# A change to a kernel

A Trainium2 kernel in Tile for eight cores. Each change is traced through the code before it is run; then its result is given, and at the end why.

## The inputs

From the reference program:

~~~python
D_MODEL = 2048
BATCH = 1
SEQ = 512
DEPTH = 1
N_META = 16
POOL_WINDOWS = (2, 4, 8, 16)
N_POOL_GROUPS = 4
POOL_GROUP_DIM = D_MODEL // 8
POOL_WIDTH = N_POOL_GROUPS * POOL_GROUP_DIM
N_FOURIER_GROUPS = 4
FOURIER_GROUP_DIM = D_MODEL // 8
FOURIER_WIDTH = N_FOURIER_GROUPS * FOURIER_GROUP_DIM
N_BRANCHES = 2
IN_WIDTH = POOL_WIDTH + FOURIER_WIDTH + N_BRANCHES * D_MODEL
N_EXPERT_GROUPS = 4
EXPERTS_PER_GROUP = 8
N_EXPERTS = N_EXPERT_GROUPS * EXPERTS_PER_GROUP
TOP_K = 2
D_EXPERT = D_MODEL // 4
MOE_BLOCK = 128
DEEPNORM_ALPHA = (2.0 * DEPTH) ** 0.25
DEEPNORM_BETA = (8.0 * DEPTH) ** -0.25
LN_EPS = 1e-5
kernel_name = "hybrid_pool_fourier_hmoe_encoder"
_drawn_inputs = setup_float32
def setup_float32(seed: int = 0) -> dict:
    key = jax.random.key(0)
    ks = jax.random.split(key, 24)
    f32 = jnp.float32
    D = D_MODEL
    nrm = lambda k, shape, scale: jax.random.normal(k, shape, f32) * scale
    return {
        "x": nrm(ks[0], (BATCH, SEQ, D), 1.0),
        "meta_tokens": nrm(ks[1], (N_META, D), 1.0),
        "in_ln_g": 1.0 + nrm(ks[2], (D,), 0.02),
        "in_ln_b": nrm(ks[3], (D,), 0.02),
        "w_in": nrm(ks[4], (DEPTH, D, IN_WIDTH), D ** -0.5),
        "b_gate": nrm(ks[5], (DEPTH, N_BRANCHES * D), 0.02),
        "w_pool_group": nrm(ks[6], (DEPTH, N_POOL_GROUPS, POOL_GROUP_DIM, POOL_GROUP_DIM), POOL_GROUP_DIM ** -0.5),
        "pool_scale": 1.0 + nrm(ks[7], (DEPTH, POOL_WIDTH), 0.02),
        "w_branch_pool": nrm(ks[8], (DEPTH, POOL_WIDTH, D), DEEPNORM_BETA * POOL_WIDTH ** -0.5),
        "w_branch_fourier": nrm(ks[9], (DEPTH, FOURIER_WIDTH, D), DEEPNORM_BETA * FOURIER_WIDTH ** -0.5),
        "w_out": nrm(ks[10], (DEPTH, D, D), DEEPNORM_BETA * D ** -0.5),
        "ln1_g": 1.0 + nrm(ks[11], (DEPTH, D), 0.02),
        "ln1_b": nrm(ks[12], (DEPTH, D), 0.02),
        "w_router_group": nrm(ks[13], (DEPTH, D, N_EXPERT_GROUPS), D ** -0.5),
        "b_router_group": nrm(ks[14], (DEPTH, N_EXPERT_GROUPS), 0.01),
        "w_router_expert": nrm(ks[15], (DEPTH, D, N_EXPERTS), D ** -0.5),
        "b_router_expert": nrm(ks[16], (DEPTH, N_EXPERTS), 0.01),
        "w_gate": nrm(ks[17], (DEPTH, N_EXPERTS, D, D_EXPERT), D ** -0.5),
        "w_up": nrm(ks[18], (DEPTH, N_EXPERTS, D, D_EXPERT), D ** -0.5),
        "w_down": nrm(ks[19], (DEPTH, N_EXPERTS, D_EXPERT, D), DEEPNORM_BETA * D_EXPERT ** -0.5),
        "ln2_g": 1.0 + nrm(ks[20], (DEPTH, D), 0.02),
        "ln2_b": nrm(ks[21], (DEPTH, D), 0.02),
    }
def setup_float32(seed=0):
    import zlib
    import numpy as np
    out = dict(_drawn_inputs(seed))
    spreads = {}
    factors = {'b_gate': 8.0,
     'pool_scale': 23.589,
     'b_router_group': 8.0,
     'b_router_expert': 8.0,
     'ln2_g': 8.268,
     'ln2_b': 7.953,
     'in_ln_b': 2.848}
    for name, (base, spread) in spreads.items():
        noise = np.random.default_rng([zlib.crc32(name.encode()), seed]).standard_normal(out[name].shape)
        drawn = base * np.exp(spread * noise) if base else spread * noise
        out[name] = __import__('jax').numpy.asarray(drawn.astype(out[name].dtype))
    for name, factor in factors.items():
        out[name] = (out[name] * factor).astype(out[name].dtype)
    return out
def setup_inputs():
    return {k: jnp.asarray(v).astype(jnp.bfloat16) for k, v in setup_float32(0).items()}
~~~

## The kernel

This version passes the check below. Parts that the changes do not touch are left out, as marked.

~~~python
import numpy as np
import ml_dtypes
import concourse.bass as bass
from concourse import mybir
from concourse.libnrt import PhysicalAddress, crosses_d2d, dma_engine_bitmask_d2d, dma_engine_bitmask_pcie, logical_to_physical_core_id
ALL = ("core_a", "core_b", "hbm")
BF = mybir.dt.bfloat16
F32 = mybir.dt.float32
AF = mybir.ActivationFunctionType
ALU = mybir.AluOpType
AX = mybir.AxisListType
SYNC = mybir.DependencyInfo(mybir.DependencyClass.Sync, mybir.DependencyReason.DATA)
L, T, D = 528, 512, 2048
ALPHA = 2.0 ** 0.25
EPS = 1e-5
S = 64
RCAP = 32
CH = [(0, 512), (512, 512), (1024, 512), (1536, 256), (1792, 256)]
RB = [(0, 512), (512, 256), (768, 256)]
BIG = 1e30
GROUPS = [list(range(8))]
def input_shard_spec():
    return {
        "x": (None, ALL, None),
        "meta_tokens": (ALL, None),
        "w_pool_group": (None, ("core_b", "hbm"), None, None),
        "pool_scale": (None, ("core_b", "hbm")),
        "w_branch_pool": (None, None, ALL),
        "w_branch_fourier": (None, None, ALL),
        "w_out": (None, None, ALL),
    }
def _bf(a):
    return np.ascontiguousarray(np.asarray(a, dtype=np.float32)).astype(ml_dtypes.bfloat16)
def _mix_constants():
    pos = np.concatenate([16 + np.arange(T), np.arange(16)])
    outp = 16 + np.arange(T).reshape(8, 4, 16).transpose(1, 0, 2).reshape(T)
    a = np.zeros((8, L, 2, T), np.float64)
    for g, win in enumerate((2, 4, 8, 16)):
        lo = np.clip(outp - win // 2, 0, L - 1)
        hi = np.clip(outp + win // 2 - 1, 0, L - 1)
        inside = (pos[:, None] >= lo[None]) & (pos[:, None] <= hi[None])
        a[g, :, 0] = inside / (hi - lo + 1)[None] - (pos[:, None] == outp[None])
    ph = 2 * np.pi * ((pos[:, None] * outp[None]) % L) / L
    full = a[:, :512, 0].reshape(8, 4, 128, 4, 8, 16)
    band = np.zeros((8, 128, 4, 160))
    for t in range(4):
        band[:, :, t, 0:128] = full[:, t, :, :, 2 * t:2 * t + 2].reshape(8, 128, 128)
        if t > 0:
            band[:, :, t, 128:144] = full[:, t, :, 3, 2 * t - 1]
        if t < 3:
            band[:, :, t, 144:160] = full[:, t, :, 0, 2 * t + 2]
    a[4:, :, 0] = np.cos(ph)
    a[4:, :, 1] = -np.sin(ph)
    a = np.concatenate([a[:, 512::2], a[:, 513::2]], axis=1)
    return _bf(a), _bf(band)
def kernel(tc, ins, outs):
    nc = tc.nc
    PS = bass.MemoryType.PSUM
    out = outs[0]
    a_np, b_np = _mix_constants()
    a_dram = nc.inline_tensor(a_np, name="mixa")
    b_dram = nc.inline_tensor(b_np, name="mixb")
    own = np.zeros((8, 128, 32), np.float32)
    for r in range(8):
        for i in range(16):
            own[r, r * 16 + i, 2 * i:2 * i + 2] = 1
    rows8 = np.zeros((8, 4, 128))
    for q in range(4):
        for h in range(2):
            rows8[2 * q + h, q, h::2] = 1
    r4_dram = nc.inline_tensor(_bf(rows8.reshape(8, 512)), name="rows8")
    tie = -2e-6 * np.concatenate([np.arange(4), np.tile(np.arange(8), 4)])
    cf = np.zeros((8, 128, 75), np.float32)
    cf[:, :, 0:36] = tie
    cf[:4, :, 36] = 1
    cf[4:, :, 37] = 1 / (16 * np.sqrt(L))
    cf[4:, :, 73] = -2 * 3.141592 / 256
    cf[4:, :, 74] = 2 * 3.141592 / 256
    cf[:, :, 38:70] = own
    cf[4:, :, 71] = -2 * 3.141592 / L
    cf[4:, :, 72] = np.pi / 2
    cf[:, :, 70] = 16 * (np.arange(128) // 16)
    cf_dram = nc.inline_tensor(cf, name="cf32")
    pid = nc.sync.partition_id()
    pidv = nc.vector.partition_id()
    pidg = nc.gpsimd.partition_id()
    pool = tc.alloc_tile_pool(name="sb", bufs=1)
    ps = tc.alloc_tile_pool(name="ps", bufs=5, space=PS)
    def sb(shape, dt, name, **kw):
        return pool.tile(shape, dt, name=name, **kw)
    def bank(dt=F32, name="bank"):
        return ps.tile([128, 512] if dt == F32 else [128, 1024], dt, name=name, tag="bank")
    def rows(n):
        return ins[n].rearrange("o (r c) -> (o r) c", c=128) if len(ins[n].shape) == 2 else ins[n].rearrange("(r c) -> r c", c=128)
    with tc.manual_schedule():
        _body(nc, tc, ins, out, pool, ps, sb, bank, rows, pid, pidv, pidg, cf_dram, r4_dram, a_dram, b_dram)
    ps.release()
    pool.release()
def _body(nc, tc, ins, out, pool, ps, sb, bank, rows, pid, pidv, pidg, cf_dram, r4_dram, a_dram, b_dram):
# ... lines 100 to 107 left out
    nc.scalar.activation(scr1[:], one1[:], AF.Sin)
    nc.sync.dma_start(out=xo[0:64, 0:1024], in_=ins["x"][0][:, 0:1024])
    nc.scalar.dma_start(out=xo[0:64, 1024:2048], in_=ins["x"][0][:, 1024:2048])
    nc.gpsimd.dma_start(out=xo[64:66], in_=ins["meta_tokens"][:, :])
# ... lines 112 to 119 left out
    wb, wo = wbo[:, 0], wbo[:, 1]
    nc.sync.dma_start(out=wb[:, 0:8], in_=ins["w_branch_pool"][0].rearrange("(k p) n -> p k n", p=128))
    def marker(name):
        mk = sb([128, 1], F32, name)
        return nc.gpsimd.memset(mk[:], 0.0)
    def after(d, ev):
        if ev is not None:
            tc.add_manual_dep(d.ins, ev.ins.name, SYNC, reason="pace the loads")
    wp = sb([128, 16, 256], BF, "wp", tag="z4")
    wir = ins["w_in"][0].rearrange("(k p) n -> p k n", p=128)
    nc.sync.dma_start(out=wp[:], in_=wir[:, :, bass.ds(pid * 256, 256)])
    wmix = sb([128, 2, 2, 256], BF, "wmix", tag="s2")
    wpg = sb([128, 2, 256], BF, "wpg")
    nc.sync.dma_start(out=wpg[:], in_=ins["w_pool_group"][0, 0].rearrange("(c p) n -> p c n", p=128))
    band = sb([128, 4, 160], BF, "band")
    am = sb([128, 5, 2, 512], BF, "am", tag="z5")
    nc.gpsimd.memset(am[:, 4], 0.0)
    wg = sb([128, 16, 2, 256], BF, "wg", tag="z3")
    cft = sb([128, 75], F32, "cft")
    tieb, mkt, selo, row0, turn, quarter = cft[:, 0:36], cft[:, 36:38], cft[:, 38:70], cft[:, 70:71], cft[:, 71:72], cft[:, 72:73]
    cbt = sb([128, 1280], BF, "cbt")
    trit, onest, iota, btri, bones = cbt[:, 0:128], cbt[:, 128:256], cbt[:, 256:320], cbt[:, 768:896], cbt[:, 896:1024]
    iota256, alt = cbt[:, 256:512], cbt[:, 1024:1280]
    pick = cbt[:, 512:768].rearrange("p (r m) -> p r m", r=8)
    rows8 = sb([8, 4, 128], BF, "rows8")
# ... lines 145 to 149 left out
    def select(o, i, pattern, op, base, cm):
        nc.gpsimd.affine_select(out=o, in_=i, pattern=pattern, compare_op=op, fill=0.0, base=base, channel_multiplier=cm)
    def constants():
        nc.gpsimd.memset(alt, 1.0)
        nc.gpsimd.memset(alt.rearrange("p (n two) -> p two n", two=2)[:, 1], -1.0)
        nc.gpsimd.memset(onest, 1.0)
        nc.gpsimd.memset(partner, 1.0)
        nc.gpsimd.tensor_copy(own_row, ident)
        nc.gpsimd.memset(cbt[:, 512:768], 1.0)
        nc.gpsimd.iota(iota256, [[1, 256]], base=0, channel_multiplier=0, allow_small_or_imprecise_dtypes=True)
        select(trit, onest, [[1, 128]], ALU.is_gt, 0, -1)
        select(bones, onest, [[-16, 8], [0, 16]], ALU.is_ge, 0, 1)
        select(bones, bones, [[16, 8], [0, 16]], ALU.is_ge, 15, -1)
        select(btri, bones, [[1, 128]], ALU.is_gt, 0, -1)
        select(partner, partner, [[-2, 64], [0, 2]], ALU.is_ge, 0, 1)
        select(partner, partner, [[2, 64], [0, 2]], ALU.is_ge, 1, -1)
        nc.gpsimd.tensor_tensor(partner, partner, own_row, ALU.subtract)
        for q in range(2):
            select(pick[:, 4 * q:4 * q + 4], pick[:, 4 * q:4 * q + 4], [[-32, 4], [-1, 32]], ALU.is_equal, q - 128 * q, 2)
    ang = sb([128, 2, 4, 512], F32, "ang", tag="z1")
    opos = sb([128, 512], F32, "opos", tag="q3")
    ipos = sb([128, 4], F32, "ipos")
    ipl = sb([128, 4], F32, "ipl")
    ipc = sb([128, 1], F32, "ipc")
    angc = sb([128, 2, 256], F32, "angc", tag="gb1")
    nc.gpsimd.iota(ipc[:], [[1, 1]], base=0, channel_multiplier=1, allow_small_or_imprecise_dtypes=True)
    nc.gpsimd.iota(opos[:], [[16, 4], [64, 8], [1, 16]], base=16, channel_multiplier=0, allow_small_or_imprecise_dtypes=True)
    nc.gpsimd.iota(ipos[:], [[128, 4]], base=16, channel_multiplier=1, allow_small_or_imprecise_dtypes=True)
    def token_mix():
        nc.vector.tensor_scalar(ipl[:], ipos[:], 1.0 / L, None, ALU.mult)
        for t in range(4):
            nc.vector.tensor_scalar(ang[:, 0, t], opos[:], ipl[:, t:t + 1], 12582912.0, ALU.mult, ALU.add)
        nc.vector.tensor_scalar(ang[:, 0], ang[:, 0], -12582912.0, -float(L), ALU.add, ALU.mult)
        for t in range(4):
            nc.vector.scalar_tensor_tensor(ang[:, 1, t], opos[:], ipos[:, t:t + 1], ang[:, 0, t], ALU.mult, ALU.add)
        nc.scalar.activation(am[:, 0:4, 1], ang[:, 1], AF.Sin, scale=turn)
        nc.vector.scalar_tensor_tensor(ang[:, 0], ang[:, 1], -1.0, ang[:, 1], ALU.mult, ALU.max)
        nc.scalar.activation(am[:, 0:4, 0], ang[:, 0], AF.Sin, bias=quarter, scale=turn)
        nc.vector.tensor_scalar(ipl[:, 0:1], ipc[:], 1.0 / 256, None, ALU.mult)
        nc.vector.tensor_scalar(angc[:, 0], iota256, ipl[:, 0:1], 12582912.0, ALU.mult, ALU.add)
        nc.vector.tensor_scalar(angc[:, 0], angc[:, 0], -12582912.0, -256.0, ALU.add, ALU.mult)
        nc.vector.scalar_tensor_tensor(angc[:, 1], iota256, ipc[:], angc[:, 0], ALU.mult, ALU.add)
        nc.vector.scalar_tensor_tensor(angc[:, 0], angc[:, 1], -1.0, angc[:, 1], ALU.mult, ALU.max)
        nc.scalar.activation(wmix[:, 0, 0], angc[:, 0], AF.Sin, bias=quarter, scale=cft[:, 73:74])
        nc.scalar.activation(wmix[:, 0, 1], angc[:, 1], AF.Sin, scale=cft[:, 74:75])
        nc.gpsimd.tensor_tensor(wmix[:, 1], wmix[:, 0], alt.unsqueeze(1).broadcast_to([128, 2, 256]), ALU.mult)
        nc.scalar.activation(scr1[:], one1[:], AF.Tanh)
        for t in range(4):
            av = am[:, t, 0].rearrange("p (t r i) -> p t r i", t=4, r=8)
            parts = [(av[:, :, 2 * t:2 * t + 2], band[:, t, 0:128].rearrange("p (t r i) -> p t r i", t=4, r=2))]
            if t > 0:
                parts.append((av[:, 3, 2 * t - 1], band[:, t, 128:144]))
            if t < 3:
                parts.append((av[:, 0, 2 * t + 2], band[:, t, 144:160]))
            for dst, src in parts:
                nc.vector.tensor_tensor(dst, dst, src, ALU.add)
    nc.scalar.dma_start(out=cft[:], in_=cf_dram[bass.ds(pida, 1)].rearrange("o p c -> (o p) c"))
    nc.scalar.dma_start(out=wre[:], in_=ins["w_router_expert"][0].rearrange("(p k) n -> p (k n)", k=16))
    def gate_weights(b, k0, k1, ev):
        after(nc.sync.dma_start(out=wg[:, k0:k1, b], in_=wir[:, k0:k1, bass.ds(pid * 256 + 2048 * (b + 1), 256)]), ev)
    def loads_1(ev):
        gate_weights(0, 3, 16, ev)
        for q in range(4):
            after(nc.sync.dma_start(out=am[32 * q:32 * q + 8, 4], in_=a_dram[bass.ds(pid, 1), 8 * (q % 2):8 + 8 * (q % 2)].rearrange("o p w n -> p (o w) n")), ev)
        gate_weights(1, 0, 16, ev)
        after(nc.sync.dma_start(out=prow2[0:2], in_=rows("b_gate")[bass.ds(pid * 2, 2)]), ev)
        after(nc.sync.dma_start(out=prow2[2:4], in_=rows("b_gate")[bass.ds(pid * 2 + 16, 2)]), ev)
        after(nc.sync.dma_start(out=prow2[4:6], in_=rows("pool_scale")), ev)
        after(nc.sync.dma_start(out=prow2[6:8], in_=rows("ln1_g")[bass.ds(pid * 2, 2)]), ev)
        after(nc.sync.dma_start(out=prow2[8:10], in_=rows("ln1_b")[bass.ds(pid * 2, 2)]), ev)
        after(nc.sync.dma_start(out=wb[:, 8:16], in_=ins["w_branch_fourier"][0].rearrange("(k p) n -> p k n", p=128)), ev)
        feed(ev, 6)
    def loads_2(ev):
        after(nc.sync.dma_start(out=rows8[:].rearrange("k q p -> k (q p)"), in_=r4_dram[:, :]), ev)
        for q, n in enumerate(("ln1_g", "ln1_b", "ln2_g", "ln2_b")):
            after(nc.sync.dma_start(out=lnr[2 * q:2 * q + 2], in_=ins[n].rearrange("o (h c) -> (o h) c", h=2)), ev)
        after(nc.sync.dma_start(out=wo, in_=ins["w_out"][0].rearrange("(k p) n -> p k n", p=128)), ev)
        feed(ev, 1)
    tiles, arrived = {}, set()
    plan = []
    for nme, e, tag in [("w_gate", 0, "W0"), ("w_up", 0, "W1"), ("w_gate", 1, "W2"), ("w_up", 1, "z1"), ("w_down", 0, "z9"),
                        ("w_down", 1, "z8"), ("w_gate", 2, "z2"), ("w_up", 2, "z3"), ("w_gate", 3, "W0"), ("w_up", 3, "W1")]:
        plan += [(nme, e, tag, i) for i in range(4)]
    for i in range(len(CH) + 1):
        plan += [("w_down", 2, "W2", i), ("w_down", 3, "z1", i)]
    def chunk_stream():
        for nme, e, tag, i in plan:
            down = nme == "w_down"
            if (nme, e) not in tiles:
                tiles[nme, e] = pool.tile([128, 4, D] if down else [128, 16, 512], BF, name=f"{nme}{e}", tag=tag)
            tl = tiles[nme, e]
            src = ins[nme][0, bass.ds(pid * 4 + e, 1)].rearrange("o (k p) n -> p (o k) n", p=128)
            if down:
                c0, w = CH[min(i, len(CH) - 1)] if e >= 2 else (i * 512, 512)
                kf = slice(2 * (i - 4), 2 * (i - 3)) if e >= 2 and i >= 4 else slice(0, 4)
                sl = (slice(None), kf, slice(c0, c0 + w))
            else:
                sl = (slice(None), slice(4 * i, 4 * i + 4))
            d = nc.sync.dma_start(out=tl[sl], in_=src[sl])
            arrived.add((nme, e, i))
            yield d
    stream = chunk_stream()
    def feed(ev=None, n=1):
        for _ in range(n):
            d = next(stream, None)
            if d is not None:
                after(d, ev)
    def need(nme, e, i=3):
        while (nme, e, i) not in arrived:
            feed()
        return tiles[nme, e]
    def keep_warm(n, ev=None):
        warm = bank(F32, "p_warm")
        for _ in range(n):
            mm = nc.tensor.matmul(warm[:], lhsT=ident, rhs=ident.unsqueeze(1).broadcast_to([128, 4, 128]), start=True, stop=True)
            after(mm, ev)
    pt = sb([128, 32], F32, "pt")
    ing, inb = pt[:, 0:16], pt[:, 16:32]
    u = sb([128, 5, 256], BF, "u", tag="t2b")
    upm = ps.tile([128, 512], F32, name="p_upm", tag="rs", bufs=3)
    nc.vector.memset(upm[:, 0:256], 0.0)
    st = sb([128, 4, 6], F32, "st")
    mv = sb([128, 2], F32, "mv")
    ve = sb([128, 1], F32, "ve")
    rst = sb([128, 1], F32, "rst")
    for c in range(4):
        nc.vector.bn_stats(st[:66, c], xo[:66, c * 512:(c + 1) * 512])
    nc.vector.bn_aggr(mv[:66], st[:66])
    nc.vector.tensor_scalar(ve[:66], mv[:66, 1:2], EPS, None, ALU.add)
    nc.gpsimd.tensor_tensor(rst[:66], ve[:66], mhalf[:66, 0:1], ALU.pow)
    tp = bank(BF, "p_tp")
    nc.tensor.transpose(tp[:, 0:32], prow[:], ident[0:32, 0:32])
    nc.vector.tensor_copy(pt[:], tp[:, 0:32])
    hs = sb([128, 2, 8, 66], BF, "hs", tag="t2a")
    hT = sb([128, 2, 8, 8, 66], BF, "hT", tag="z2")
    with tc.collective(replica_groups=GROUPS, shared_outs=[hT[:, 0], hT[:, 1]], sems=2) as cc:
        inc = []
        for h in range(2):
            xn = nc.vector.tensor_scalar(xo[:66, h * 1024:(h + 1) * 1024], xo[:66, h * 1024:(h + 1) * 1024], mv[:66, 0:1], rst[:66], ALU.subtract, ALU.mult)
        after(nc.sync.dma_start(out=band[:], in_=b_dram[bass.ds(pid, 1)].rearrange("o p t n -> p (o t) n")), xn)
        gate_weights(0, 0, 3, xn)
        for h in range(2):
            tb = [bank(BF, "p_tb") for _ in range(2)]
            for kk in range(8):
                k = 8 * h + kk
                nc.tensor.transpose(tb[kk % 2][:, kk * 128:kk * 128 + 66], xo[:66, k * 128:(k + 1) * 128], ident[0:66, 0:66])
            for kk in range(8):
                k = 8 * h + kk
                src = tb[kk % 2][:, kk * 128:kk * 128 + 66]
                if kk % 2 == 1:
                    nc.scalar.activation(hs[:, h, kk], src, AF.Identity, bias=inb[:, k:k + 1], scale=ing[:, k:k + 1])
                else:
                    nc.vector.tensor_scalar(hs[:, h, kk], src, ing[:, k:k + 1], inb[:, k:k + 1], ALU.mult, ALU.add)
            inc.append(cc.remote_dma_broadcast_einops(hT[:, h], hs[:, h], remote_sem=cc.sems[h], repeat="R p k i -> S p R k i"))
        keep_warm(11)
        loads_1(marker("mk1"))
        constants()
        token_mix()
        for h in range(2):
            cc.wait_inc(cc.sems[h], inc[h], acquire=[hT[:, h]])
    up = [bank(F32, "p_up") for _ in range(4)]
    for h in range(2):
        for t in range(4):
            for kk in range(8):
                for i in range(2):
                    nc.tensor.matmul(up[t][64 * i:64 * i + 64, 0:256], lhsT=hT[:, h, 2 * t + i, kk, 0:64], rhs=wp[:, 8 * h + kk], start=h == 0 and kk == 0, stop=h == 1 and kk == 7)
        for kk in range(8):
            for j in range(2):
                q = 64 * (kk % 2) + 32 * j
                nc.tensor.matmul(upm[q:q + 8, 0:256], lhsT=hT[:, h, :, kk, 64 + j], rhs=wp[:, 8 * h + kk], start=h == 0 and kk < 2, stop=h == 1 and kk >= 6)
    for t in range(4):
        if t % 2 == 0:
            nc.vector.tensor_copy(u[:, t], up[t][:, 0:256])
        else:
            nc.scalar.copy(u[:, t], up[t][:, 0:256])
    nc.vector.tensor_copy(u[:, 4], upm[:, 0:256])
    w1 = sb([128, 2, 256], BF, "w1", tag="t2c")
    for c in range(2):
        nc.vector.scalar_tensor_tensor(w1[:, c], wpg[:, c], mkt[:, 0:1], wmix[:, c, 0], ALU.mult, ALU.add)
    vv = sb([128, 2, 2, 512], BF, "vv", tag="q5")
    for c in range(2):
        for w in range(2):
            vp = bank(F32, "p_vp")
            for t in range(5):
                nc.tensor.matmul(vp[:], lhsT=u[:, t, c * 128:(c + 1) * 128], rhs=am[:, t, w], start=t == 0, stop=t == 4)
            if w == 0:
                nc.vector.tensor_copy(vv[:, c, w], vp[:])
            else:
                nc.scalar.copy(vv[:, c, w], vp[:])
    tp2 = bank(BF, "p_tp2")
    nc.tensor.transpose(tp2[:, 0:10], prow2[:], ident[0:10, 0:10])
    pt2 = sb([128, 10], F32, "pt2")
    nc.vector.tensor_copy(pt2[:], tp2[:, 0:10])
    psc = sb([128, 2], F32, "psc")
    nc.vector.tensor_scalar(psc[:], pt2[:, 4:6], mkt[:, 0:1], mkt[:, 1:2], ALU.mult, ALU.add)
    hbg = sb([128, 4], F32, "hbg")
    nc.vector.tensor_scalar(hbg[:], pt2[:, 0:4], 0.5, None, ALU.mult)
    zf = sb([128, 2, 512], BF, "zf", tag="t2a")
    for m in range(2):
        zp = bank(F32, "p_zp")
        n = 0
        for c in range(2):
            for w in range(2):
                nc.tensor.matmul(zp[:], lhsT=(wmix[:, c, 1] if w else w1[:, c])[:, m * 128:(m + 1) * 128], rhs=vv[:, c, w], start=n == 0, stop=n == 3)
                n += 1
        nc.vector.tensor_scalar(zf[:, m], zp[:], psc[:, m:m + 1], None, ALU.mult)
    wrg = sb([128, 64], BF, "wrg")
    wro = sb([128, 2, 36], BF, "wro")
    l1f = sb([128, 2, 16], BF, "l1f")
    brt = sb([128, 36], BF, "brt")
    zall = sb([128, 8, 2, 512], BF, "zall", tag="z1")
    lnr = sb([8, D // 2], BF, "lnr", tag="q5")
    with tc.collective(replica_groups=GROUPS, shared_outs=[zall[:]], sems=1) as cc:
        inc = cc.remote_dma_broadcast_einops(zall[:], zf[:], remote_sem=cc.sems[0], repeat="R p m t -> S p R m t")
        loads_2(marker("mk2"))
        nc.gpsimd.dma_start(out=wro[:, :, 0:4], in_=ins["w_router_group"][0, bass.ds(pidg * 256, 256)].rearrange("(m p) n -> p m n", p=128))
        nc.gpsimd.dma_start(out=wro[:, :, 4:36], in_=ins["w_router_expert"][0, bass.ds(pidg * 256, 256)].rearrange("(m p) n -> p m n", p=128))
        nc.gpsimd.dma_start(out=wrg[:], in_=ins["w_router_group"][0].rearrange("(p k) n -> p (k n)", k=16))
        nc.gpsimd.dma_start(out=l1f[:, 0], in_=ins["ln1_g"][0].rearrange("(p k) -> p k", k=16))
        nc.gpsimd.dma_start(out=l1f[:, 1], in_=ins["ln1_b"][0].rearrange("(p k) -> p k", k=16))
        nc.gpsimd.dma_start(out=brt[:, 0:4], in_=ins["b_router_group"][0:1, :].broadcast_to([128, 4]))
        nc.gpsimd.dma_start(out=brt[:, 4:36], in_=ins["b_router_expert"][0:1, :].broadcast_to([128, 32]))
        cc.wait_inc(cc.sems[0], inc, acquire=[zall[:]])
    thy = sb([128, 8, 512], F32, "thy", tag="z9")
# ... lines 374 to 376 left out
    for m in range(2):
        for b in range(2):
            gp = bank(F32, "p_gp")
            for k in range(16):
                mm = nc.tensor.matmul(gp[:], lhsT=wg[:, k, b, m * 128:(m + 1) * 128], rhs=hT[:, k // 8, :, k % 8, 0:64].rearrange("p r (t i) -> p t r i", t=4), start=k == 0, stop=k == 15)
                n += 1
                if 46 <= n < 60 and n % 6 == 4:
                    feed(mm)
            nc.scalar.activation(th[:, b, m], gp[:], AF.Tanh, bias=hbg[:, 2 * b + m:2 * b + m + 1], scale=0.5)
    hown = sb([128, 2, 512], F32, "hown", tag="q4")
    for m in range(2):
        nc.vector.tensor_scalar(hown[:, m].rearrange("p (t r i) -> p r t i", t=4, r=8), hT[:, bass.ds(pidv // 4, 1), :, bass.ds(pidv % 4 * 2 + m, 1), 0:64].rearrange("p a r b (t i) -> p (a r b) t i", t=4), ALPHA, None, ALU.mult)
    gb = sb([128, 2, 36], F32, "gb")
    tmpr = sb([128, 2, 16, 36], F32, "tmpr", tag="q3")
    for q in range(2):
        nc.vector.tensor_tensor(tmpr[:, q, :, 0:4], wrg[:].rearrange("p (k n) -> p k n", k=16), l1f[:, q].unsqueeze(2).broadcast_to([128, 16, 4]), ALU.mult)
        nc.vector.tensor_tensor(tmpr[:, q, :, 4:36], wre[:].rearrange("p (k n) -> p k n", k=16), l1f[:, q].unsqueeze(2).broadcast_to([128, 16, 32]), ALU.mult)
        nc.vector.tensor_reduce(gb[:, q], tmpr[:, q].rearrange("p k n -> p n k"), op=ALU.add, axis=AX.X)
    gw = sb([128, 2, 36], F32, "gw")
    gwh = sb([128, 2, 37], BF, "gwh")
# ... lines 397 to 401 left out
    def router_weights():
        gps = bank(F32, "p_gps")
        nc.tensor.matmul(gps[:, 0:72], lhsT=onef[:], rhs=gb[:].rearrange("p q n -> p (q n)"), start=True, stop=True)
        nc.vector.tensor_scalar(gt[:], gps[:, 0:36], 1.0 / D, None, ALU.mult)
        nc.vector.tensor_tensor(bt[:], gps[:, 36:72], brt[:], ALU.add)
        nc.vector.tensor_tensor(bt[:], bt[:], tieb, ALU.add)
        for m in range(2):
            nc.vector.scalar_tensor_tensor(gw[:, m], wro[:, m], pt2[:, 6 + m:7 + m], gt[:], ALU.mult, ALU.subtract)
        nc.vector.tensor_copy(gwh[:, :, 0:36], gw[:])
        nc.vector.tensor_tensor(gwl[:, :, 0:36], gw[:], gwh[:, :, 0:36], ALU.subtract)
# ... lines 412 to 416 left out
    with tc.collective(replica_groups=GROUPS, shared_outs=[mallt[:, m, h] for m in range(2) for h in range(2)] + [rall[:], vown[:], xs[:, 0], xs[:, 1]], sems=8) as cc:
        for m in range(2):
            for th_ in range(2):
# ... lines 420 to 429 left out
                feed(marker(f"mk3{m}{th_}"), (1, 1, 1, 3)[2 * m + th_])
                if m == 0 and th_ == 1:
                    router_weights()
        for q in range(4):
# ... lines 434 to 437 left out
        for m in range(2):
            for th_ in range(2):
                tok = slice(th_ * 256, th_ * 256 + 256)
                for mo in range(2):
                    for r in range(8):
                        nc.tensor.matmul(op[mo][th_][:, 0:256], lhsT=wo[:, 2 * r + m, mo * 128:(mo + 1) * 128], rhs=mallt[:, m, th_, r], start=m == 0 and r == 0, stop=m == 1 and r == 7)
                    if m == 1:
                        nc.vector.scalar_tensor_tensor(vT[:, mo, tok], op[mo][th_][:, 0:256], 0.5, hown[:, mo, tok], ALU.mult, ALU.add)
# ... lines 446 to 472 left out
        def ln_rows(qs):
            for q in qs:
                for c in range(2):
                    lp = bank(F32, "p_lp")
                    nc.tensor.matmul(lp[:], lhsT=rows8[:, q], rhs=lnr[:, c * 512:(c + 1) * 512], start=True, stop=True)
                    nc.scalar.activation((gb1 if q < 2 else gb2)[:, q % 2, c * 512:(c + 1) * 512], lp[:], AF.Copy, scale=ALPHA if q == 1 else 1.0)
        ln_rows(range(4))
        rv = rall[:, :, 0:148].rearrange("p r (t n) -> p t n r", t=4)
        sq4 = sb([128, 2, 4], F32, "sq4")
        nc.vector.tensor_reduce(sq4[:, 0], rv[:, :, 36], op=ALU.add, axis=AX.X)
        nc.vector.tensor_reduce(sq4[:, 1], rall[:, :, 148:152].rearrange("p r t -> p t r"), op=ALU.add, axis=AX.X)
        st2 = sb([128, 2, 4, 1], F32, "st2")
        mu, rstd = st2[:, 0], st2[:, 1]
        nc.vector.tensor_scalar(mu, sq4[:, 0].unsqueeze(2), 1.0 / D, None, ALU.mult)
        mu2 = sb([128, 4, 1], F32, "mu2")
        var = sb([128, 4, 1], F32, "var")
        nc.vector.tensor_tensor(mu2[:], mu, mu, ALU.mult)
        nc.vector.tensor_scalar(var[:], sq4[:, 1].unsqueeze(2), 1.0 / D, EPS, ALU.mult, ALU.add)
        keep_warm(9, nc.vector.tensor_tensor(var[:], var[:], mu2[:], ALU.subtract))
        nc.gpsimd.tensor_tensor(rstd, var[:], mhalf[:].unsqueeze(2), ALU.pow)
        rt = sb([128, 4, 36], F32, "rt")
        nc.vector.tensor_reduce(rt[:], rv[:, :, 0:36], op=ALU.add, axis=AX.X)
        lg = sb([128, 4, 36], F32, "lg")
        nc.vector.tensor_tensor(lg[:], rt[:], rstd.broadcast_to([128, 4, 36]), ALU.mult)
        nc.vector.tensor_tensor(lg[:], lg[:], bt[:].unsqueeze(1).broadcast_to([128, 4, 36]), ALU.add)
        gl = lg[:, :, 0:4]
        el = lg[:, :, 4:36]
        gm = sb([128, 4, 1], F32, "gm")
        nc.vector.tensor_reduce(gm[:], gl, op=ALU.max, axis=AX.X)
        gd = sb([128, 4, 4], F32, "gd")
        nc.vector.tensor_tensor(gd[:], gl, gm[:].broadcast_to([128, 4, 4]), ALU.subtract)
        neg = sb([128, 4, 4], F32, "neg")
        nc.vector.tensor_scalar(neg[:], gd[:], 0.0, -BIG, ALU.is_lt, ALU.mult)
        ml = sb([128, 4, 32], F32, "ml")
        nc.vector.tensor_tensor(ml[:].rearrange("p t (g e) -> p t g e", g=4), el.rearrange("p t (g e) -> p t g e", g=4), neg[:].unsqueeze(3).broadcast_to([128, 4, 4, 8]), ALU.add)
        top = sb([128, 4, 8], F32, "top")
        for t in range(4):
            nc.vector.max(top[:, t], ml[:, t])
        m1, m2 = top[:, :, 0:1], top[:, :, 1:2]
        mb32 = sb([128, 4, 32], BF, "mb32")
        nc.vector.tensor_tensor(mb32[:], ml[:], m2.broadcast_to([128, 4, 32]), ALU.is_ge)
        cp = bank(F32, "p_cp")
        nc.tensor.matmul(cp[:, 0:128], lhsT=trit, rhs=mb32[:].rearrange("p t e -> p (t e)"), start=True, stop=False)
        for t in range(3):
            nc.tensor.matmul(cp[:, 32 * t + 32:128].rearrange("p (t e) -> p t e", e=32), lhsT=onest, rhs=mb32[:, t:t + 1].broadcast_to([128, 3 - t, 32]), start=False, stop=t == 2)
        st3 = sb([128, 2, 4, 1], F32, "st3")
        nc.gpsimd.tensor_copy(st3[:, 0], rstd)
# ... lines 520 to 527 left out
        for c, vop in enumerate(vops):
            for t in range(4):
                for jj in range(2):
                    for h in range(2):
                        nc.tensor.matmul(vop[32 * t:32 * t + 32, jj * 256:(jj + 1) * 256], lhsT=pick[:, 4 * h + 2 * c + jj], rhs=vown[:, t], start=jj == 0 and h == 0, stop=jj == 1 and h == 1)
        rG = sb([128, 4, 4], F32, "rG")
        nG = sb([128, 4, 4], F32, "nG")
        nc.vector.scalar_tensor_tensor(rG[:], gd[:], 0.0, rstd.broadcast_to([128, 4, 4]), ALU.is_ge, ALU.mult)
        nc.vector.scalar_tensor_tensor(nG[:], rG[:], -1.0, mu.broadcast_to([128, 4, 4]), ALU.mult, ALU.mult)
        vg = sb([128, 4, 4, 256], BF, "vg", tag="z5")
        off = sb([128, 128], F32, "off")
        slot32 = sb([128, 4, 32], F32, "slot32")
        slotg = sb([128, 4, 8], BF, "slotg")
        Q = sb([128, 4, 8, S], BF, "Q")
        def masked(t):
            for g in range(4):
                if g < 2:
                    nc.vector.tensor_scalar(vg[:, t, g], vnat[:, t], mu[:, t], rG[:, t, g:g + 1], ALU.subtract, ALU.mult)
                elif g == 2:
                    nc.gpsimd.tensor_scalar(vg[:, t, g], vnat[:, t], mu[:, t], rG[:, t, g:g + 1], ALU.subtract, ALU.mult)
                else:
                    nc.scalar.activation(vg[:, t, g], vnat[:, t], AF.Identity, bias=nG[:, t, g:g + 1], scale=rG[:, t, g:g + 1])
# ... lines 550 to 555 left out
        nc.vector.tensor_tensor(slot32[:].rearrange("p t e -> p (t e)"), cp[:, 0:128], off[:], ALU.add)
        nc.vector.tensor_reduce(slotg[:], slot32[:].rearrange("p t (g e) -> p t e g", g=4), op=ALU.min, axis=AX.X)
        for t in range(4):
            nc.vector.tensor_tensor(Q[:, t], iota.unsqueeze(1).broadcast_to([128, 8, S]), slotg[:, t].unsqueeze(2).broadcast_to([128, 8, S]), ALU.is_equal)
            if t < 3:
                masked(t + 1)
        nc.gpsimd.tensor_tensor(rtmp[:], rtmp[:], gb1[:, 0], ALU.mult)
        nc.gpsimd.tensor_tensor(resid[:], rtmp[:], gb1[:, 1], ALU.add)
        U = sb([128, 2, 2, 128], BF, "U")
# ... lines 565 to 569 left out
        nc.vector.tensor_scalar(kept[:], slot32[:], float(S), None, ALU.is_lt)
        nc.vector.tensor_reduce(pres[:], kept[:].rearrange("p t (s e) -> p t s e", s=8), op=ALU.max, axis=AX.X)
        nc.vector.tensor_scalar(rks[:], pres[:], -1e4, 1e4, ALU.mult, ALU.add)
        xg = sb([128, 8, 2, 4 * S], BF, "xg", tag="z3")
        n = 0
        for m in range(2):
            if m == 1:
                rkp = bank(F32, "p_rkp")
                nc.tensor.matmul(rkp[:, 0:32], lhsT=btri, rhs=pres[:].rearrange("p t s -> p (t s)"), start=True, stop=False)
                for t in range(3):
                    nc.tensor.matmul(rkp[:, 8 * t + 8:32].rearrange("p (t s) -> p t s", s=8), lhsT=bones, rhs=pres[:, t:t + 1].broadcast_to([128, 3 - t, 8]), start=False, stop=t == 2)
            gpb = [bank(F32, "p_gpb") for _ in range(4)]
            for t, g in [(t, g) for t in range(4) for g in range(4)] if m == 0 else [(t, g) for g in range(4) for t in range(4)]:
# ... lines 583 to 605 left out
        gs = sb([128, 4, 1], F32, "gs")
        nc.vector.tensor_reduce(gs[:], ge[:], op=ALU.add, axis=AX.X)
        den = sb([128, 4, 1], F32, "den")
        nc.vector.scalar_tensor_tensor(den[:], ex[:], 1.0, gs[:], ALU.add, ALU.mult)
# ... lines 610 to 612 left out
        nc.vector.tensor_tensor(wt[:, 0], wt[:, 0], wt[:, 1], ALU.subtract)
        mll = ml[:, :, bass.ds(pidv * 4, 4)]
        mbo = mb32[:, :, bass.ds(pidv * 4, 4)]
        g1 = sb([128, 4, 4], F32, "g1")
        g2 = sb([128, 4, 4], F32, "g2")
        nc.vector.tensor_tensor(g1[:], mll, m1.broadcast_to([128, 4, 4]), ALU.is_ge)
        nc.vector.tensor_tensor(g2[:], mbo, wt[:, 1].broadcast_to([128, 4, 4]), ALU.mult)
        nc.vector.tensor_tensor(g1[:], g1[:], wt[:, 0].broadcast_to([128, 4, 4]), ALU.mult)
        nc.vector.tensor_tensor(g1[:], g1[:], g2[:], ALU.add)
        P = sb([128, 4, 4, S], BF, "P", tag="t2a")
        PG = sb([128, 4, 4, S], BF, "PG", tag="t2b")
        slot = sb([128, 4, 4], BF, "slot")
        nc.vector.tensor_copy(slot[:], slot32[:, :, bass.ds(pidv * 4, 4)])
        nc.vector.tensor_tensor(P[:].rearrange("p t e s -> p (t e) s"), iota.unsqueeze(1).broadcast_to([128, 16, S]), slot[:].rearrange("p t e -> p (t e)").unsqueeze(2).broadcast_to([128, 16, S]), ALU.is_equal)
        ovt = sb([128, 3, 4, 32], F32, "ovt", tag="q5")
        nc.vector.tensor_tensor(rks[:].rearrange("p t s -> p (t s)"), rkp[:, 0:32], rks[:].rearrange("p t s -> p (t s)"), ALU.add)
        nc.vector.tensor_scalar(rok[:], rks[:], float(RCAP), None, ALU.is_lt)
        nc.vector.tensor_tensor(ovt[:, 0].rearrange("p t (s e) -> p t s e", s=8), kept[:].rearrange("p t (s e) -> p t s e", s=8), rok[:].unsqueeze(3).broadcast_to([128, 4, 8, 4]), ALU.mult)
        nc.vector.tensor_tensor(ovt[:, 0], mb32[:], ovt[:, 0], ALU.subtract)
        idx = sb([128, 2, 4, 1], F32, "idx")
        idb = sb([128, 4, 1], BF, "idb")
        rko = rks[:, :, bass.ds(pidv, 1)]
        nc.vector.tensor_scalar(idx[:, 0], rko, 16.0, 112.0, ALU.is_ge, ALU.mult)
        nc.vector.tensor_scalar(idx[:, 1], rko, float(RCAP), 1e4, ALU.is_ge, ALU.mult)
        nc.vector.tensor_tensor(idx[:, 0], idx[:, 0], idx[:, 1], ALU.add)
        nc.vector.scalar_tensor_tensor(idb[:], idx[:, 0], row0, rko, ALU.add, ALU.add)
        W = sb([128, 4, 256], BF, "W", tag="t2c")
        nc.vector.tensor_tensor(W[:], iota256.unsqueeze(1).broadcast_to([128, 4, 256]), idb[:].broadcast_to([128, 4, 256]), ALU.is_equal)
        ovs = sb([128, 1], F32, "ovs")
        nc.vector.tensor_reduce(ovs[:], ovt[:, 0], op=ALU.add, axis=AX.XY)
        nc.scalar.activation(scr1[:], one1[:], AF.Silu)
    he = [sb([128, 4, S], BF, f"he{e}") for e in range(4)]
    yt2 = sb([128, 2, D], BF, "yt2", tag="z5")
    y = [yt2[:, pr] for pr in range(2)]
    def gate_up(e, between=None):
        gu = bank(F32, "p_gu")
        guv = gu[:].rearrange("p (q f s) -> p q f s", q=2, f=4)
        for q, nme in enumerate(("w_gate", "w_up")):
            for i in range(4):
                w = need(nme, e, i)
                for f in range(4):
                    for k in range(4 * i, 4 * i + 4):
                        nc.tensor.matmul(guv[:, q, f], lhsT=w[:, k, f * 128:(f + 1) * 128], rhs=xs[:, k % 2, k // 2, e * S:(e + 1) * S], start=q == 0 and f == 0 and k == 0, stop=q == 1 and f == 3 and k == 15)
                if q == 1 and between is not None:
                    between(i)
        sg = sb([128, 4, S], F32, f"sg{e}", tag="sg", bufs=2)
        nc.scalar.activation(sg[:], guv[:, 0], AF.Silu)
        nc.vector.tensor_tensor(he[e][:], sg[:], guv[:, 1], ALU.mult)
    def down(pr, c):
        c0, w_ = CH[c] if pr else (512 * c, 512)
        if pr:
            for h in range(2):
# ... lines 665 to 667 left out
                for kf in range(4):
                    for i in range(2):
                        w = need("w_down", 2 + i, c + (c == 4 and kf >= 2))
                        nc.tensor.matmul(yb[64 * i:64 * i + 64, 0:hw], lhsT=he[2 + i][:, kf], rhs=w[:, kf, cs], start=kf == 0, stop=kf == 3)
                nc.scalar.copy(y[pr][:, cs], yb[:, 0:hw])
# ... lines 673 to 683 left out
    gate_up(0)
    nc.vector.tensor_tensor(PG[:].rearrange("p t e s -> p (t e) s"), P[:].rearrange("p t e s -> p (t e) s"), g1[:].rearrange("p t e -> p (t e)").unsqueeze(2).broadcast_to([128, 16, S]), ALU.mult)
    orp = bank(F32, "p_orp")
    for t in range(4):
        nc.tensor.matmul(orp[32 * t:32 * t + 32, 0:8], lhsT=selo, rhs=rks[:, t], start=True, stop=True)
    V = sb([128, 2, 8, 16], BF, "V")
    nc.vector.tensor_tensor(V[:].rearrange("p a s r -> p s a r"), iota[:, 0:32].rearrange("p (a r) -> p a r", a=2).unsqueeze(1).broadcast_to([128, 8, 2, 16]), orp[:, 0:8].unsqueeze(2).unsqueeze(3).broadcast_to([128, 8, 2, 16]), ALU.is_equal)
    gate_up(1)
    ub = bank(BF, "p_ub")
# ... lines 693 to 698 left out
    for pr in range(2):
        for t in range(4):
            nc.tensor.matmul(zb[:, pr * 256:(pr + 1) * 256], lhsT=PG[:, t, 2 * pr:2 * pr + 2].rearrange("p e s -> p (e s)"), rhs=W[:, t], start=pr == 0 and t == 0, stop=pr == 1 and t == 3)
    nc.scalar.copy(zt[:].rearrange("p r n -> p (r n)"), zb[:])
    for c in range(4):
# ... lines 704 to 721 left out
    with tc.If(over > 0):
        nc.vector.tensor_tensor(ovt[:, 1], ml[:], m1.broadcast_to([128, 4, 32]), ALU.is_ge)
        nc.vector.tensor_tensor(ovt[:, 1], ovt[:, 1], wt[:, 0].broadcast_to([128, 4, 32]), ALU.mult)
        nc.vector.tensor_tensor(ovt[:, 2], mb32[:], wt[:, 1].broadcast_to([128, 4, 32]), ALU.mult)
        nc.vector.tensor_tensor(ovt[:, 1], ovt[:, 1], ovt[:, 2], ALU.add)
        nc.vector.tensor_tensor(ovt[:, 1], ovt[:, 1], ovt[:, 0], ALU.mult)
# ... lines 728 to 737 left out
        with tc.For_i(0, 64, 1) as ei:
            e, b = ei // 2, ei % 2
            for q, nme in enumerate(("w_gate", "w_up")):
                nc.gpsimd.dma_start(out=fw0[:, :, q * 256:(q + 1) * 256], in_=ins[nme][0, bass.ds(e, 1), :, bass.ds(b * 256, 256)].rearrange("o (k p) n -> p (o k) n", p=128))
            nc.gpsimd.dma_start(out=fw1[:], in_=ins["w_down"][0, bass.ds(e, 1), bass.ds(b * 256, 256)].rearrange("o (k p) n -> p (o k) n", p=128))
            fp = bank(F32, "p_fp")
            for k in range(16):
# ... lines 745 to 752 left out
            for c in range(2):
                cs = slice(c * 512, (c + 1) * 512)
                yp = bank(F32, "p_fy")
                for h in range(2):
                    for f in range(2):
                        nc.tensor.matmul(yp[:], lhsT=hf[:, h, f], rhs=fw1[:, f, 1024 * h + 512 * c:1024 * h + 512 * c + 512], start=h == 0 and f == 0, stop=h == 1 and f == 1)
                nc.vector.scalar_tensor_tensor(resid[:, cs], yp[:], cow[:, bass.ds(e, 1)], resid[:, cs], ALU.mult, ALU.add)
    every = sb([128, 8, D // 2], BF, "every", tag="z3")
    nc.gpsimd.memset(every[:], 0.0)
    rs = [ps.tile([128, 512], F32, name=f"p_rs{c}", tag="rs", bufs=3) for c in range(3)]
    def between(i):
        if i == 3:
            for b, (c0, w) in enumerate(RB):
                nc.tensor.matmul(rs[b][:, 0:w], lhsT=ident, rhs=resid[:, c0:c0 + w], start=True, stop=False)
# ... lines 767 to 772 left out
    def send(c):
        inc = cc.remote_dma_broadcast_einops(recv[c], part[c], remote_sem=cc.sems[c], rearrange="R (S i) a c -> S (R i) a c")
        cc.wait_inc(cc.sems[c], inc, acquire=[recv[c]])
    def combine(c):
        down(1, c)
        c0, w = CH[c]
        sp = [bank(F32, "p_sp") for _ in range(2)]
        for pr in range(2):
            for a in range(2):
                nc.tensor.matmul(sp[a][:, 0:w], lhsT=zt[:, pr, a * 128:(a + 1) * 128], rhs=y[pr][:, c0:c0 + w], start=pr == 0, stop=pr == 1)
        nc.scalar.copy(part[c][:, 0], sp[0][:, 0:w])
        nc.vector.tensor_copy(part[c][:, 1], sp[1][:, 0:w])
        send(c)
    def total(c, banks=range(3)):
        c0, w = CH[c]
        h, p0 = c0 // 1024, c0 % 1024
        for b, (b0, bw) in enumerate(RB):
            lo, hi = max(p0, b0), min(p0 + w, b0 + bw)
            if lo < hi and b in banks:
                for a in range(2):
                    nc.tensor.matmul(rs[b][:, lo - b0:hi - b0], lhsT=U[:, h, a], rhs=recv[c][:, a, lo - p0:hi - p0], start=False, stop=c >= 2 and a == 1)
                for j in range(bw // 256 if c >= 2 else 0):
                    nc.vector.bn_stats(stf[:, b0 // 256 + j], rs[b][:, j * 256:(j + 1) * 256])
# ... lines 796 to 805 left out
    HD = D // 2
# ... lines 807 to 811 left out
    NP = 4
    PW = HD // NP
    view = [rs[0][:, 0:256], rs[0][:, 256:512], rs[1][:, 0:256], rs[2][:, 0:256]]
    def centre(c):
        cs = slice(c * PW, (c + 1) * PW)
        nc.vector.scalar_tensor_tensor(rr[:, cs], view[c], mvt[:, 0:1], gb2[:, 0, cs], ALU.subtract, ALU.mult)
    def finish(c):
        cs = slice(c * PW, (c + 1) * PW)
        nc.vector.scalar_tensor_tensor(fin[:, cs], rr[:, cs], rf[:], gb2[:, 1, cs], ALU.mult, ALU.add)
    with tc.collective(replica_groups=GROUPS, shared_outs=[every[:]], sems=NP + 1) as cc:
# ... lines 822 to 832 left out
        for arm in tc.SwitchCoreId([mybir.EngineType.Pool]):
# ... lines 834 to 838 left out
            for c in range(NP):
# ... lines 840 to 844 left out
                for k, ph in enumerate((slice(0, 32), slice(32, 128)) if c == 0 else (slice(0, 128),)):
# ... lines 846 to 848 left out
                    else:
                        cc.remote_dma(every[ph, me, cs], fin[ph, cs], remote_sem=sem, pid=root.pnc, routing_id=root.rid, dma_engine_mask=mask)
    ov = out[0].rearrange("(r q) (h c) -> (q h) r c", r=8, h=2)
    root_only = pid < 1
# ... lines 853 to 863 left out
~~~

## The check

Each version is built for the chip and then run in the instruction-level simulator with its race detector on. The run must end, and the outputs must be finite and agree with the reference within bounds. A version can fail by a data race, a semaphore race, a deadlock, NaN or inf, wrong values, a read of memory that it has not written, or a refusal by the build. The simulator fills memory that was never written with NaN and refuses most reads of bytes that still belong to an earlier tile. Tile gives a tile its slot at its first write; tiles of one tag take their slots in the order in which the code first writes them, while other ready work may be reordered; a deadlock over slots is found when the kernel is built.

## Change 1, to the kernel above

~~~diff
--- before.py
+++ after.py
@@ -51,7 +51,7 @@
             band[:, :, t, 144:160] = full[:, t, :, 0, 2 * t + 2]
     a[4:, :, 0] = np.cos(ph)
     a[4:, :, 1] = -np.sin(ph)
-    a = np.concatenate([a[:, 512::2], a[:, 513::2]], axis=1)
+    a = a[:, 512:]
     return _bf(a), _bf(band)
 def kernel(tc, ins, outs):
     nc = tc.nc
@@ -210,7 +210,7 @@
     def loads_1(ev):
         gate_weights(0, 3, 16, ev)
         for q in range(4):
-            after(nc.sync.dma_start(out=am[32 * q:32 * q + 8, 4], in_=a_dram[bass.ds(pid, 1), 8 * (q % 2):8 + 8 * (q % 2)].rearrange("o p w n -> p (o w) n")), ev)
+            after(nc.sync.dma_start(out=am[32 * q:32 * q + 16, 4], in_=a_dram[bass.ds(pid, 1)].rearrange("o p w n -> p (o w) n")), ev)
         gate_weights(1, 0, 16, ev)
         after(nc.sync.dma_start(out=prow2[0:2], in_=rows("b_gate")[bass.ds(pid * 2, 2)]), ev)
         after(nc.sync.dma_start(out=prow2[2:4], in_=rows("b_gate")[bass.ds(pid * 2 + 16, 2)]), ev)
@@ -314,9 +314,8 @@
                 for i in range(2):
                     nc.tensor.matmul(up[t][64 * i:64 * i + 64, 0:256], lhsT=hT[:, h, 2 * t + i, kk, 0:64], rhs=wp[:, 8 * h + kk], start=h == 0 and kk == 0, stop=h == 1 and kk == 7)
         for kk in range(8):
-            for j in range(2):
-                q = 64 * (kk % 2) + 32 * j
-                nc.tensor.matmul(upm[q:q + 8, 0:256], lhsT=hT[:, h, :, kk, 64 + j], rhs=wp[:, 8 * h + kk], start=h == 0 and kk < 2, stop=h == 1 and kk >= 6)
+            q = 32 * (kk % 4)
+            nc.tensor.matmul(upm[q:q + 16, 0:256], lhsT=hT[:, h, :, kk, 64:66], rhs=wp[:, 8 * h + kk], start=h == 0 and kk < 4, stop=h == 1 and kk >= 4)
     for t in range(4):
         if t % 2 == 0:
             nc.vector.tensor_copy(u[:, t], up[t][:, 0:256])
~~~

### Trace

1. Hunks, in order.
- `_mix_constants`: the even/odd concatenation of the last 16 rows becomes `a[:, 512:]`. It touches `a_dram`.
- `loads_1`: each of four DMAs now writes `am[32 * q:32 * q + 16, 4]` from all of the core's `a_dram` rows. Before, it wrote 8 partitions from 8 rows. It touches `am` (tag z5).
- Projection: the `j` loop goes. `q = 32 * (kk % 4)`, the output is `upm[q:q + 16, 0:256]`, `lhsT=hT[:, h, :, kk, 64:66]`, and the start and stop flags change. It touches the `upm` bank (tag rs), `hT` and `wp`. No tag, semaphore or tile shape is altered.

2. Constant. `a` has 528 rows, so `a[:, 512:]` is [8, 16, 2, 512]; the old concatenation was 8 + 8 = 16 rows, the same shape. `pos[512 + j] = j`, so row j now belongs to meta token j. `band` is built earlier from `a[:, :512, 0]`, untouched. `_bf` makes the slice contiguous.

3. DMA shapes. `a_dram[bass.ds(pid, 1)]` is [1, 16, 2, 512], and the rearrangement gives [16, 2, 512]. The destination `am[32q:32q+16, 4]` is [16, 2, 512]. For q = 0 the partitions are 0..15, for q = 1 they are 32..47, and for q = 3 they are 96..111: all inside 128 and disjoint. `nc.gpsimd.memset(am[:, 4], 0.0)` comes earlier and overlaps each DMA, so Tile's access tracking orders the pair. Partitions 16..31 of each block keep zero from that memset.

4. Does the order of projected rows match the constants? `hT[:, h, :, kk, 64:66]` is [128, 8, 2], with r outer and the pair inner. Column c = 2r + j. `nc.gpsimd.dma_start(out=xo[64:66], in_=ins["meta_tokens"][:, :])` holds the core's two rows, and the spec shards the 16 tokens over all eight cores, so core r holds tokens 2r and 2r + 1. Column 0 is token 0, column 7 is r = 3, j = 1, token 7, and column 15 is token 15. This agrees with natural rows of `a`.

5. Is the stationary operand legal? Element steps are 8 * 66 = 528 for r and 1 for the pair, with 16 columns in all. It has two free dims that do not merge. The Trainium skill's SBUF page describes an operand as a start address plus step/count pairs and reports stationary operands with a later step measured on silicon; 528 also fits the 16-bit step. K is 128 on both sides, and the output is 16 partitions by 256 columns, as M and N require. The start address at element 64 is bf16 aligned. A builder limit on free dims for this operand is not visible, and remains a small risk.

6. PSUM flags by hand. For h = 0, kk = 0..3 write quadrants 0, 32, 64, 96, each with start true. kk = 4 returns to quadrant 0 with start false and adds; kk = 7 adds at 96. For h = 1, kk = 0..3 add, and kk = 4..7 carry stop, the last write to each quadrant. Might a later start erase an open group? The PSUM page limits the clear to the bank times the quadrants written, and 16 rows stay inside one quadrant, so each start clears only its own group.

7. What of rows 16..31 of each quadrant, read by `nc.vector.tensor_copy(u[:, 4], upm[:, 0:256])`? `nc.vector.memset(upm[:, 0:256], 0.0)` wrote all 128 partitions, start clears bits rather than data, and no matmul names those rows. They are read as 0, not NaN. The copy spans the whole written range, so it depends on all sixteen matmuls as well as the memset.

8. Is the sum unchanged? Block b of `u[:, 4]` holds the part of the projection from kk = b and b + 4, for both h. All eight kk occur once: {0,4}, {1,5}, {2,6}, {3,7}. The `vp` matmul at t = 4 contracts over 128 partitions, where each block meets the same 16 rows of `am[:, 4]`, so the four parts add to the full projection. Before, two parts per parity did so. Four bf16 roundings replace two, a negligible change.

9. Neighbours and order. The `hT` read follows both `cc.wait_inc(..., acquire=[hT[:, h]])`, and slice 64:66 is the pair the old j = 0, 1 reads covered. Of `am`, `token_mix` changes only `am[:, 0:4]`, which is clear of block 4. Sixteen matmuls replace 32 on one queue; no feed or semaphore count hangs on them. Two TensorE writes to different column tiles of one bank are allowed by the quoted tiling guide, and all of them use K = 128, so no row tiles differ.

10. Weighing. No fault is found. The riskiest new access is the two-dim `lhsT=hT[:, h, :, kk, 64:66]`; its column order is closed by the natural rows of `a[:, 512:]`, its shape by `upm[q:q + 16, 0:256]`. The forecast is a pass, with a build refusal as the remaining doubt.

Verdict before the run: it passes the check (chance of passing: 91 in 100).

### Result

The version was refused by the build.

~~~text
AssertionError: matmul: the stationary operand (lhsT) lowers to [[8448, 128], [528, 8], [1, 2]], which must be a [K, M] pattern with exactly one free dimension (got 3 dims including the partition dim); slice or rearrange lhsT so its free dims merge (the compiler back end: "RHS AP can only have one free dimension")
~~~

## Trying a fix

The build refuses the stationary operand of the `upm` matmul, `hT[:, h, :, kk, 64:66]`. In the message, 8448 = 2 * 8 * 8 * 66 is the row of `hT` over 128 partitions, [528, 8] walks the eight cores (528 = 8 * 66), and [1, 2] is the meta pair. A pair spans 2 elements, not 528, so the free dims cannot merge, while `lhsT` must have exactly one. The change's `64:66` slice set this off; step 5 of the trace left it only as a small risk. A repair that keeps the natural rows and the sixteen matmuls has to supply the 16 columns, ordered 2r + j, as one free dim. Returning to one j per matmul would undo the change, since its output partitions could not interleave. Packing the pairs once per h into a small tile keeps the natural rows, the four blocks and the sixteen matmuls.

~~~diff
--- before.py
+++ after.py
@@ -309,5 +309,7 @@
             cc.wait_inc(cc.sems[h], inc[h], acquire=[hT[:, h]])
     up = [bank(F32, "p_up") for _ in range(4)]
+    hm = sb([128, 2, 8, 16], BF, "hm", tag="t2c")
     for h in range(2):
+        nc.vector.tensor_copy(hm[:, h].rearrange("p k (r i) -> p r k i", i=2), hT[:, h, :, :, 64:66])
         for t in range(4):
             for kk in range(8):
@@ -316,5 +318,5 @@
         for kk in range(8):
             q = 32 * (kk % 4)
-            nc.tensor.matmul(upm[q:q + 16, 0:256], lhsT=hT[:, h, :, kk, 64:66], rhs=wp[:, 8 * h + kk], start=h == 0 and kk < 4, stop=h == 1 and kk >= 4)
+            nc.tensor.matmul(upm[q:q + 16, 0:256], lhsT=hm[:, h, kk], rhs=wp[:, 8 * h + kk], start=h == 0 and kk < 4, stop=h == 1 and kk >= 4)
     for t in range(4):
         if t % 2 == 0:
~~~

`hm[:, h, kk]` is 16 adjacent elements, one free dim, with column 2r + j as the natural constant rows need. Each copy reads `hT` after its `wait_inc`, and both sides are [128, 8, 8, 2]. `hm` takes 512 bytes per partition in tag `t2c`, below the 1024 of `w1`, so the tag does not grow; `w1` waits for matmuls that precede it. The remaining doubts are an unseen user of `t2c` and a fault in the rest of the change that the refusal hid; both look small. Chance of passing: 90 in 100.

The patched version passed the check.

The run confirms that the patched version builds and passes; the version was not run on a chip. The patch cures the fault for the check and keeps the four 16-row blocks and the sixteen matmuls. It gives up the direct read of `hT`: one vector copy now stands between each half's arrival and its meta matmuls, two copies in all. The pass does not prove the shared tag `t2c` apart from the rest. No other fully printed `lhsT` shows the slip.

## Why change 1 failed

The rule comes from the build's own message: a stationary operand must be [K, M] with exactly one free dimension. Here the two free dims, [528, 8] and [1, 2], would count as one only if the outer step equalled the inner count times the inner step.

In the passing kernel the operand was `hT[:, h, :, kk, 64 + j]`. The integer index drops the pair, so only the step over the cores is left. The `j` loop that the change removed is what protected it.

On a chip. The build refuses this version, so no program exists and nothing reaches a chip.

The trace in hindsight. Step 5 went wrong. It saw "two free dims that do not merge" and called the operand acceptable, with "A builder limit on free dims for this operand is not visible, and remains a small risk." It leaned on the SBUF page's measured stationary reads with a later step. How the chip addresses such a step is one question; how many free dims the builder accepts for `lhsT` is another, and the first could not close the second.

The printed code gave a hint: where the shape of a `lhsT` can be read from it, the operand has one free dim or is made so. `PG[:, t, 2 * pr:2 * pr + 2].rearrange("p e s -> p (e s)")` merges explicitly, while the many-dim pattern over `hT` in the gate matmul stands in `rhs`. Step 10 named this access as the riskiest and kept a build refusal as a doubt, but it settled only the column order and the shape, which do not bear on the count of free dims. Its "No fault is found" and its forecast of a pass are wrong for the same reason as step 5.

The column order of step 4, the flags of step 6 and the sum of step 8 hold, and the patched version relies on all three.

To carry over. When a change widens a `lhsT` slice from one index to a range, write out its step/count pairs and check that the free dims merge into one. A multi-dim `rhs` elsewhere in the kernel is no evidence for `lhsT`.
